# A change to a kernel

A Trainium2 kernel in raw Bass. Each change is traced through the code before it is run; then its result is given, and at the end why.

## The inputs

From the reference program:

~~~python
D_MODEL = 1024
BATCH = 1
SEQ = 256
DEPTH = 1
CHUNK = 64
ATTN_HEADS = 8
ATTN_KV_HEADS = 2
HEAD_DIM = 64
ATTN_WIDTH = ATTN_HEADS * HEAD_DIM
KV_WIDTH = ATTN_KV_HEADS * HEAD_DIM
ATTN_SCALE = HEAD_DIM ** -0.5
IDX_HEADS = 4
IDX_DIM = 64
IDX_ROPE_DIM = 32
IDX_SCALE = (IDX_HEADS ** -0.5) * (IDX_DIM ** -0.5)
IDX_TOPK_MAX = 256
QUERY_BLOCK = 128
POOL_GROUPS = 4
POOL_WINDOWS = (2, 4, 8, 16)
POOL_WIDTH = 512
POOL_GROUP_DIM = POOL_WIDTH // POOL_GROUPS
N_EXPERTS = 32
TOP_K = 4
EXPERT_DIM = D_MODEL
SWIGLU_ALPHA = 1.702
SWIGLU_LIMIT = 7.0
EXPERT_BLOCK = 256
ROPE_THETA = 10000.0
NORM_EPS = 1e-6
IN_SPLITS = (ATTN_WIDTH, KV_WIDTH, KV_WIDTH, IDX_HEADS * IDX_DIM, IDX_DIM, IDX_HEADS, POOL_WIDTH, D_MODEL, D_MODEL)
IN_WIDTH = ATTN_WIDTH + 2 * KV_WIDTH + IDX_HEADS * IDX_DIM + IDX_DIM + IDX_HEADS + POOL_WIDTH + 2 * D_MODEL
kernel_name = "hybrid_dsa_pool_moe_block"
_drawn_inputs = setup_inputs
def setup_inputs(seed: int = 0) -> dict:
    key = jax.random.key(seed)
    ks = jax.random.split(key, 24)
    L = DEPTH
    def normal(k, shape, scale):
        return jax.random.normal(k, shape, jnp.float32) * scale
    x = normal(ks[0], (BATCH, SEQ, D_MODEL), 1.0)
    offsets = jax.random.randint(ks[1], (BATCH, 1), 0, 16, dtype=jnp.int32) * CHUNK
    positions = jnp.arange(SEQ, dtype=jnp.int32)[None, :] + offsets
    return {
        "x": x,
        "positions": positions,
        "norm1_g": 1.0 + normal(ks[2], (L, D_MODEL), 0.05),
        "w_in": normal(ks[3], (L, D_MODEL, IN_WIDTH), D_MODEL ** -0.5),
        "q_norm_g": 1.0 + normal(ks[4], (L, HEAD_DIM), 0.05),
        "k_norm_g": 1.0 + normal(ks[5], (L, HEAD_DIM), 0.05),
        "idx_k_norm_g": 1.0 + normal(ks[6], (L, IDX_DIM), 0.05),
        "idx_k_norm_b": normal(ks[7], (L, IDX_DIM), 0.05),
        "w_branch_attn": normal(ks[8], (L, ATTN_WIDTH, D_MODEL), ATTN_WIDTH ** -0.5),
        "pool_mix_w": normal(ks[9], (L, POOL_GROUPS, POOL_GROUP_DIM, POOL_GROUP_DIM), POOL_GROUP_DIM ** -0.5),
        "pool_scale": 1.0 + normal(ks[10], (L, POOL_WIDTH), 0.05),
        "w_branch_pool": normal(ks[11], (L, POOL_WIDTH, D_MODEL), POOL_WIDTH ** -0.5),
        "w_out": normal(ks[12], (L, D_MODEL, D_MODEL), D_MODEL ** -0.5),
        "norm2_g": 1.0 + normal(ks[13], (L, D_MODEL), 0.05),
        "router_w": normal(ks[14], (L, D_MODEL, N_EXPERTS), D_MODEL ** -0.5),
        "router_b": normal(ks[15], (L, N_EXPERTS), 0.01),
        "w_gate_up": normal(ks[16], (L, N_EXPERTS, D_MODEL, 2 * EXPERT_DIM), D_MODEL ** -0.5),
        "b_gate_up": normal(ks[17], (L, N_EXPERTS, 2 * EXPERT_DIM), 0.02),
        "w_down": normal(ks[18], (L, N_EXPERTS, EXPERT_DIM, D_MODEL), EXPERT_DIM ** -0.5),
        "b_down": normal(ks[19], (L, N_EXPERTS, D_MODEL), 0.02),
    }
def setup_inputs(seed=0):
    import zlib
    import numpy as np
    out = dict(_drawn_inputs(seed))
    spreads = {}
    factors = {'q_norm_g': 2.762, 'b_gate_up': 5.549, 'b_down': 6.459}
    for name, (base, spread) in spreads.items():
        noise = np.random.default_rng([zlib.crc32(name.encode()), seed]).standard_normal(out[name].shape)
        drawn = base * np.exp(spread * noise) if base else spread * noise
        out[name] = __import__('jax').numpy.asarray(drawn.astype(out[name].dtype))
    for name, factor in factors.items():
        out[name] = (out[name] * factor).astype(out[name].dtype)
    return out
~~~

## The kernel

This version passes the check below. Parts that the changes do not touch are left out, as marked.

~~~python
import concourse.bass as bass
from concourse import mybir
from contextlib import ExitStack
P = 128
SEQ = 256
D = 1024
NB = SEQ // P
KC = D // P
HEADS, KV, HD = 8, 2, 64
IH, ID, IROPE = 4, 64, 32
CHUNK = 64
N_SEL = 64
GROUPS, PW = 4, 512
WINDOWS = (2, 4, 8, 16)
E, TOPK = 32, 4
T = 64
PAIRS = E // 2
# ... lines 18 to 24 left out
K_IDENT, K_TRI, K_ONES, K_IOTA, K_INVF = 0, 128, 256, 384, 448
K_W = 480
R_QG, R_KG, R_IG, R_IB, R_RB = 0, 64, 128, 192, 256
R_W = 288
P_G1, P_PS, P_G2 = 0, 8, 12
P_W = 20
GU_SLOTS, DN_SLOTS = 8, 2
# ... lines 32 to 34 left out
EARLY = 5
UW = 4096
HW = 2048
# ... lines 38 to 49 left out
def block_kernel(nc, x_d, pos_d, w_in, w_a, w_b, w_out, mix_d, router_d, w_gu, w_dn, b_dn,
# ... lines 51 to 56 left out
    with ctx:
        def sb(name, width, dt=f32, parts=P):
            return ctx.enter_context(nc.sbuf_tensor(name, [parts, width], dt))
        def sem(name):
            return ctx.enter_context(nc.semaphore(name))
# ... lines 62 to 66 left out
        gu_slot = [slot[s] for s in (0, 1, 6, 7, 3, 9, 4, 8)]
# ... lines 68 to 79 left out
        hT_t, siga_t, sigp_t = (scr[:, HW * j:HW * j + HW] for j in range(3))
        gu_sb, gu1_t = scr[:, 0:1024], scr[:, 1024:2048]
        actT_t, dsb = scr[:, 2048:3072], scr[:, 3072:4096]
# ... lines 83 to 89 left out
        consts = sb("consts", K_W)
        rows = sb("rows", R_W)
        cols = sb("cols", P_W)
        bgu_t = sb("bgu", E * KC * 2)
# ... lines 94 to 98 left out
        rank_t = sb("rank", NB * E)
        g2_t = sb("g2", KC)
        gat_t = sb("gates", NB * E)
        ident = consts[:, K_IDENT:K_IDENT + P]
        tri = consts[:, K_TRI:K_TRI + P]
        ones = consts[:, K_ONES:K_ONES + P]
        iota = consts[:, K_IOTA:K_IOTA + T]
        invf = consts[:, K_INVF:K_INVF + 32]
# ... lines 107 to 121 left out
        gate_t = [[xn_t[:, :], ptb[:, 0:HW]], [half[4], half[5]]]
        wo = [v3(slot[5][:, :], 4), v3(slot[2][:, :], 4)]
        out_w = [wo[0][:, :, 0:512], wo[0][:, :, 512:1024], wo[1][:, :, 0:512], wo[1][:, :, 512:1024]]
        out_t1, out_s1, out_u = v3(xn_t[:, :], 4), v3(sigp_t[:, 0:512], 4), sigp_t[:, 512:1024]
# ... lines 126 to 137 left out
        gu1 = gu1_t.rearrange("p (c g s) -> p c g s", c=KC, g=2)
        actT = [v3(actT_t[:, 512 * e:512 * e + 512], KC) for e in range(2)]
        sg, up1 = v3(gu_sb[:, 0:512], KC), v3(gu_sb[:, 512:1024], KC)
        sel = selb.rearrange("p (b e s) -> p b e s", b=NB, e=2)
# ... lines 142 to 148 stand in the diff
        GATE_BANKS = [[bank[j] for j in (2, 3, 4, 5)], [bank[j] for j in (0, 1, 2, 3)]]
        TB = [bank[6], bank[7]]
        SUM = [[bank[4], bank[0]], [bank[5], bank[1]]]
        GB, DB, TU, XY, SB = bank[0:2], bank[2], [bank[3], bank[6]], bank[4:6], bank[7]
# ... lines 153 to 158 left out
        gu_in = [sem(f"gu_in{s}") for s in range(GU_SLOTS)]
        gu_used = [sem(f"gu_used{s}") for s in range(GU_SLOTS)]
        dn_in = [sem(f"dn_in{j}") for j in range(DN_SLOTS)]
        dn_used = [sem(f"dn_used{j}") for j in range(DN_SLOTS)]
        bgu_in, g2_in, turned_ready, turned_read = sem("bgu_in"), sem("g2_in"), sem("turned_ready"), sem("turned_read")
# ... lines 164 to 166 left out
        rw_in, bd_in = sem("rw_in"), sem("bd_in")
# ... lines 168 to 174 left out
        roped = sem("roped")
        relu_ready, relu_used = sem("relu_ready"), sem("relu_used")
        mixedT_ready = sem("mixedT_ready")
        att_masked, att_exp, prob_ready = sem("att_masked"), sem("att_exp"), sem("prob_ready")
        merged_ready, x2_ready = sem("merged_ready"), sem("x2_ready")
# ... lines 180 to 186 stand in the diff
        gu_done = [gu_used[3], gu_used[7]]
# ... lines 188 to 195 stand in the diff
        d_done, d_copied = dn_used[1], sem("d_copied")
        JOBS = ["T0", "T1", "S", "X0", "X1", "Y0", "Y1", "Y2", "Y3"]
        done = {j: sem(f"{j}_done") for j in JOBS}
        read = {j: sem(f"{j}_read") for j in JOBS}
        groups = [(C_K, 290), (C_K + 290, 290), (C_Q, 512), (C_POOL, 512),
                  (C_GA, 512), (C_GA + 512, 512), (C_GP, 512), (C_GP + 512, 512)]
        def pre_unit_src(u):
            if u < 16:
                c0, n = groups[u // 2]
                k0 = 4 * (u % 2)
                return w_in[k0 * P:(k0 + 4) * P, c0:c0 + n].rearrange("(k p) n -> p k n", p=P), n * 4
# ... lines 207 to 209 left out
        def gu_src(e, i):
            return w_gu[bass.ds(e * D + i * 2 * P, 2 * P), :].rearrange("(p k) n -> p (k n)", k=2)
# ... lines 212 to 227 left out
        def _(sp):
            def unit_free(u):
                if u < 8 and u % 2 == 1:
                    sp.wait_ge(job_ready, u + 1)
                elif u < 8:
                    sp.wait_ge(unit_used[u], 1)
                elif u < 16:
                    sp.wait_ge(prod_done, N_PROD * (u // 4 - 1))
                elif u in LAST_OF_BRANCH:
# ... lines 237 to 239 left out
            def pre_unit(u):
# ... lines 241 to 245 left out
                elif u >= HALVES:
# ... lines 247 to 250 left out
            def load_gu(i, e):
                sp.dma_start(gu_slot[i][:, :], gu_src(e, i % 4)).then_inc(gu_in[i], 16)
# ... lines 253 to 258 left out
            first = v3(half[0][:, 0:w], 4)
            for h in range(2):
                sp.dma_start(x[:, 0, 512 * h:512 * h + 512], x_d[0:P, 512 * h:512 * h + 512]).then_inc((x_in[0], x_rest)[h], 16)
                sp.dma_start(first[:, 2 * h:2 * h + 2, :], src[:, 2 * h:2 * h + 2, :]).then_inc((weights_begun, unit_in[0])[h], 16)
# ... lines 263 to 267 left out
            sp.sem_inc(gu_in[3], 16)
# ... lines 269 to 283 left out
            sp.dma_start(early[0], gu_src(0, 3)[:, 0:HW]).then_inc(early_in[0], 16)
# ... lines 285 to 287 left out
            def gates_a(expert, used, first=0, end=4):
                for i in range(first, end):
                    sp.wait_ge(gu_used[i], used)
                    load_gu(i, expert)
            def gates_b(expert, used, first=0, end=4):
                for i in range(first, end):
                    sp.wait_ge(gu_used[4 + i], used)
                    load_gu(4 + i, expert + 1)
# ... lines 296 to 299 left out
            def downs_b(expert, used):
                for j in range(DN_SLOTS):
                    sp.wait_ge(dn_used[j], used)
# ... lines 303 to 314 stand in the diff
                gates_a(2 * p, p, 0, ahead)
                downs_a(2 * p - 2, 2 * p - 1)
                gates_a(2 * p, p, ahead, 4)
                gates_b(2 * p, p, 0, ahead)
                downs_b(2 * p - 2, 2 * p)
                gates_b(2 * p, p, ahead, 4)
            sp.wait_ge(n_ready, 1)
            n = sp.value_load(n_t[0:1, 0:1], min_val=PAIRS, max_val=4 * PAIRS)
            downs_a(2 * EARLY - 2, 2 * EARLY - 1)
            with sp.Fori(EARLY - 1, n - 1) as it:
                here, q, q2, q3 = sp.snap(2 * ((it + 1) % PAIRS)), sp.snap(it + 1), sp.snap(2 * it + 2), sp.snap(2 * it + 3)
                gates_a(here, q)
                downs_b(sp.snap(2 * (it % PAIRS)), q2)
                gates_b(here, q)
                downs_a(here, q3)
            last = sp.snap(n + 0)
            sp.wait_ge(gu_used[0], last)
            sp.dma_start(gu_slot[0][:, :], dn_src(E - 1, 0)).then_inc(last_in[0], 16)
            sp.wait_ge(gu_used[1], last)
            for r in range(2):
                sp.dma_start(gu_slot[1][:, HW * r:HW * r + HW], dn_src(E - 1, 1)[:, HW * r:HW * r + HW]).then_inc(last_in[1 + r], 16)
# ... lines 336 to 341 left out
        def _(pool_e):
            pool_e.wait_ge(unit_in[0], 16)
            pool_e.dma_start(consts[:, P:K_W], consts_d[:, P:K_W]).then_inc(small_in, 16)
            pool_e.dma_start(rows[:, :], rows_d.to_broadcast([P, R_W])).then_inc(small_in, 16)
            pool_e.dma_start(posi[:, :], pos_d).then_inc(small_in, 16)
            pool_e.wait_ge(unit_in[2], 16)
            pool_e.dma_start(bands_t, bands_d).then_inc(late_in, 16)
            pool_e.dma_start(mixw, mix_d.rearrange("g c d -> c g d")).then_inc(late_in, 16)
            pool_e.dma_start(bgu_t[:, :], bgu_d).then_inc(bgu_in, 16)
            for k in range(2):
# ... lines 352 to 362 stand in the diff
                act.wait_ge(ms_ready, which)
                nc.scalar.activation(small[:, col:col + n], small[:, col:col + n], ACT.Sqrt).then_inc(root_ready, 1)
            act.dma_start(ident, consts_d[:, 0:P]).then_inc(ident_in, 16)
            act.dma_start(cols[:, :], cols_d).then_inc(cols_in, 16)
            for s in (*gu_copied, act_ready, d_copied, d_copied, read["T0"], read["T1"], read["S"]):
# ... lines 368 to 378 left out
            def job(j, dst):
                for b in range(NB):
# ... lines 381 to 383 left out
                    nc.scalar.activation(dst[:, b, :], src, ACT.Copy, scale=small[:, 128 + b:129 + b]).then_inc(job_read, 1)
            def copy_p1(g, gate):
                act.wait_ge(prod_done, N_PROD * g + 1)
                nc.scalar.activation(gate[:, 0, 0:512], GATE_BANKS[g][0][:, :], ACT.Copy).then_inc(p1_copied, 1)
            def gate_rest(g, gate, b, half, count):
                act.wait_ge(prod_read, N_SUM * g + count)
                t = gate[:, b, 512 * half:512 * half + 512]
                nc.scalar.activation(t, t, ACT.Sigmoid, scale=small[:, 128 + b:129 + b]).then_inc(gate_done, 1)
            def tcopy(j, dst, n=BANK, func=ACT.Copy):
# ... lines 393 to 408 left out
            tcopy(TJ_KI, kiT_t[:, :], SEQ)
# ... lines 410 to 441 left out
            nc.scalar.activation(out_u, bank[0][:, :], ACT.Copy).then_inc(p1_copied, 1)
            tcopy(TJ_M + 2, hT[:, 0:4, P:2 * P])
            for b in range(NB):
# ... lines 445 to 448 left out
                act.wait_ge(xn_ready, NB + 2 * b + 1)
                nc.scalar.activation(xn[:, b, :], x[:, b, :], ACT.Copy, scale=small[:, 128 + b:129 + b]).then_inc(xn_ready, 1)
            for b in range(NB):
# ... lines 452 to 459 stand in the diff
                nc.scalar.activation(gu_sb[:, 0:512], GB[0][:, :], ACT.Copy).then_inc(gu_copied[0], 1)
            def sigmoid(count):
                act.wait_ge(clipped, count)
                nc.scalar.activation(sg, gu1[:, :, 0, :], ACT.Sigmoid, scale=ALPHA).then_inc(sig_ready, 1)
            def copy_d(e, count):
                act.wait_ge(d_done, count)
                nc.scalar.activation(dsb[:, 512 * e:512 * e + 512], DB[:, :], ACT.Copy).then_inc(d_copied, 1)
            def pair(q, q1, q2, q3, last):
                act.wait_ge(done["S"], q)
                nc.scalar.activation(selgT, SB[:, :], ACT.Copy).then_inc(read["S"], 1)
                copy_gu(1, q, q2)
                sigmoid(q2)
                copy_d(0, q2)
                if not last:
                    copy_gu(0, q1, q3)
                    sigmoid(q3)
                    copy_d(1, q3)
            copy_gu(0, 1, 1)
            sigmoid(1)
# ... lines 479 to 485 stand in the diff
            nc.scalar.activation(dsb[:, 512:1024], DB[:, :], ACT.Copy).then_inc(last_copied, 1)
            for b in range(NB):
                act.wait_ge(sum_done, 2 * b + 1)
                nc.scalar.activation(x[:, b, 0:512], SUM[b][0][:, :], ACT.Copy).then_inc(out_ready[0], 1)
        @block.vector
        def _(dve):
# ... lines 492 to 502 left out
            def gained(j, c0, b, gain):
                dve.wait_ge(t_ready, j + 1)
                g = cols[:, gain + c0:gain + c0 + 4].unsqueeze(2).to_broadcast([P, 4, P])
                V.tensor_tensor(hT[:, c0:c0 + 4, b * P:b * P + P], v3(TB[j % 2][:, :], 4), g, ALU.mult).then_inc(t_read[j % 2], 1)
            for j in range(4):
                dve.sem_inc(read[f"Y{j}"], 3)
# ... lines 509 to 553 left out
            q4 = qq.rearrange("p b (h n) -> p b h n", h=HEADS)
# ... lines 555 to 592 left out
            rope(k4, [kdup[:, :, :, 0:64], kdup[:, :, :, 64:128]], KV, 32, 1).then_inc(roped, 1)
            dve.wait_ge(roped, 1)
# ... lines 595 to 600 left out
            V.tensor_copy(kd4[:, :, 1, IROPE:], ki3[:, :, IROPE:]).then_inc(roped, 1)
            dve.wait_ge(roped, 2)
            rope(qi4, [qi4], IH, 16, 2).then_inc(roped, 1)
            dve.wait_ge(roped, 3)
# ... lines 605 to 611 left out
            rope(q4, [q4], HEADS, 32, 1).then_inc(roped, 1)
            dve.wait_ge(roped, 4)
# ... lines 614 to 654 left out
            for b in range(NB):
                nk = P * (b + 1)
                per = BANK // nk
                first = TJ_S0 if b == 0 else TJ_S1
                if b == 1:
                    dve.wait_ge(t_ready, TJ_X + 4)
                for j in range(HEADS // per):
                    dve.wait_ge(t_ready, first + j + 1)
                    h0 = 4 * (j // 2) + j % 2 if b == 1 else j
                    V.scalar_tensor_tensor(out=att[b][:, h0:h0 + 2 * per - 1:2, :], in0=v3(TB[(first + j) % 2][:, :], per),
                                           scalar=SCALE, in1=pen[:, b, 0:nk].unsqueeze(1).to_broadcast([P, per, nk]),
                                           op0=ALU.mult, op1=ALU.add).then_inc(t_read[(first + j) % 2], 1)
# ... lines 667 to 674 left out
            def take_pooled(j):
                dve.wait_ge(t_ready, TJ_POOL + j + 1)
                V.tensor_tensor(pooledT[:, 2 * j:2 * j + 2, :], v3(TB[(TJ_POOL + j) % 2][:, :], 2),
                                cols[:, P_PS + 2 * j:P_PS + 2 * j + 2].unsqueeze(2).to_broadcast([P, 2, SEQ]),
# ... lines 679 to 705 left out
            def out_part(i):
# ... lines 707 to 717 left out
                elif i >= 2:
# ... lines 719 to 742 left out
                V.tensor_tensor(out, a, b, op).then_inc(out_sums_ready, 1)
            def out_add(*which):
                x11, x12, x21, x22 = x[:, 0, 0:512], x[:, 0, 512:1024], x[:, 1, 0:512], x[:, 1, 512:1024]
                u4 = sigp_t[:, 0:512]
# ... lines 747 to 761 stand in the diff
                dve.wait_ge(xn_ready, NB + 2 * b + 1)
                root_and_reciprocal(128 + b, 1, 1.0 / D, 4 + b)
                j = TJ_R[b]
                dve.wait_ge(t_ready, j + 1)
                V.scalar_tensor_tensor(out=lgp[:, b, 0:E], in0=TB[j % 2][:, 0:E], scalar=small[:, 128 + b:129 + b],
                                       in1=rows[:, R_RB:R_RB + E], op0=ALU.mult, op1=ALU.add).then_inc(t_read[j % 2], 1)
                dve.wait_ge(t_read[j % 2], j // 2 + 1)
                step(V.max(out=tops[:, 8 * b:8 * b + 8], in_=lgp[:, b, 0:E]))
                step(V.memset(tops[:, 8 * b + TOPK:8 * b + 8], PAD))
                step(V.match_replace(out=rwork[:, b, :], in_to_replace=tops[:, 8 * b:8 * b + 8], in_values=lgp[:, b, :], imm_value=REPL))
                V.tensor_scalar(msk[:, b, :], rwork[:, b, 0:E], -3.395e38, None, ALU.is_lt).then_inc(chosen_ready, 1)
                V.tensor_scalar(small[:, 190 + b:191 + b], tops[:, 8 * b:8 * b + 1], -1.0, None, ALU.mult).then_inc(lg_ready, 1)
                dve.wait_ge(chosen_ready, b + 1)
            for i in range(3):
                out_sum(i)
# ... lines 777 to 792 stand in the diff
            V.tensor_copy(first_cnt, TB[j % 2][:, P:P + E])
            V.tensor_scalar(first_off, TB[j % 2][:, P:P + E], BIG_RANK, None, ALU.add).then_inc(t_read[j % 2], 1)
            dve.wait_ge(t_read[j % 2], j // 2 + 1)
# ... lines 796 to 799 left out
            out_add(10)
# ... lines 801 to 805 left out
            V.tensor_tensor(rank[:, 1, :], TB[j % 2][:, 0:E], notm[:, 1, :], ALU.add).then_inc(t_read[j % 2], 1)
# ... lines 807 to 812 left out
            V.tensor_tensor(first_cnt, TU[0][:, 0:E], first_cnt, ALU.add).then_inc(count_read, 1)
# ... lines 814 to 821 left out
            def make_gates():
# ... lines 823 to 826 left out
                V.tensor_tensor(gat, gex, small[:, 220:222].unsqueeze(2).to_broadcast([P, NB, E]), ALU.mult).then_inc(gates_ready, 1)
                dve.wait_ge(gates_ready, 1)
            def take_xgT(count):
                for h in range(2):
                    dve.wait_ge(done[f"X{h}"], count)
                    g = g2_t[:, 4 * h:4 * h + 4].unsqueeze(2).to_broadcast([P, 4, P])
                    V.tensor_tensor(xgT[:, 4 * h:4 * h + 4, :], v3(XY[h][:, :], 4), g, ALU.mult).then_inc(read[f"X{h}"], 1)
            def scale_gates(p, sels, made, made2, turned):
                dve.wait_ge(sel_ready, sels)
                if turned is not None:
                    dve.wait_ge(done["S"], turned)
                for b in range(NB):
                    g = gat[:, b, bass.ds(2 * p, 2)].unsqueeze(2).unsqueeze(2).to_broadcast([P, 2, 2, T])
# ... lines 840 to 845 left out
                dve.wait_ge(done["X1"], made)
# ... lines 847 to 849 left out
            def swiglu(e, expert, cnt, cnt1):
                for h in range(2):
                    dve.wait_ge(done[f"T{h}"], cnt)
                    bias = bgu[:, bass.ds(expert, 1), 4 * h:4 * h + 4, :].rearrange("p e c g -> p (e c) g")
                    V.tensor_tensor(gu1[:, 4 * h:4 * h + 4, :, :], v4(TU[h][:, :], 4, 2),
                                    bias.unsqueeze(3).to_broadcast([P, 4, 2, T]), ALU.add).then_inc(read[f"T{h}"], 1)
                for h in range(2):
                    dve.wait_ge(read[f"T{h}"], cnt1)
# ... lines 858 to 867 left out
            def add_to_x(count):
                for j in range(4):
                    b, h = j // 2, j % 2
                    dve.wait_ge(done[f"Y{j}"], count)
                    V.tensor_tensor(x[:, b, 512 * h:512 * h + 512], XY[h][:, :], x[:, b, 512 * h:512 * h + 512],
                                    ALU.add).then_inc(read[f"Y{j}"], 1)
            def pair(here, after, after2, sels, q, q1, q2, q3, q4, first, last):
                if not first:
                    add_to_x(q2)
                copy_gu(1, q)
                if not last:
                    take_xgT(q1)
                swiglu(1, 2 * here + 1, q2, q3)
                if not last:
                    add_to_x(q3)
                    copy_gu(0, q1)
                    swiglu(0, 2 * after, q3, q4)
                    scale_gates(after, sels, q1, q4, q)
                    make_sel(after2)
# ... lines 887 to 892 left out
            dve.wait_ge(turned_ready, 1)
            V.tensor_copy(bgu_t[:, :].rearrange("p (e j k g) -> p e j k g", e=E, j=2, k=4),
                          DB[:, :].rearrange("p (k e j g) -> p e j k g", k=4, e=E, j=2)).then_inc(turned_read, 1)
            dve.wait_ge(turned_read, 1)
# ... lines 897 to 907 left out
        def _(pe):
            MM = nc.tensor.matmul
            for j in range(DN_SLOTS):
                pe.sem_inc(dn_used[j], 1)
            for j in range(4):
                pe.sem_inc(done[f"Y{j}"], 2)
# ... lines 914 to 920 left out
            def transposes(j, srcs):
                dst = t_job(j)
                for k, s in enumerate(srcs):
                    ins = nc.tensor.transpose(dst[:, k * P:k * P + P], s, ident)
# ... lines 925 to 933 left out
            def free_banks(j):
                if j == BJ_WB:
                    pe.wait_ge(prod_read, N_SUM)
                elif j == BJ_WB + 1:
                    pe.wait_ge(prod_read, N_SUM + 5)
                elif j == BJ_WA:
                    pe.wait_ge(prod_read, 2 * N_SUM)
                elif j >= 3:
                    pe.wait_ge(job_read, 2 * (j - 2))
            def projection(j, between=None, under={}):
                free_banks(j)
                n = groups[j][1]
                for half in range(2):
# ... lines 947 to 952 left out
                    for b in range(NB):
                        for k in range(4):
# ... lines 955 to 959 left out
                            ins = MM(bank[PAIR[j][b]][:, 0:n], hT[:, kc, b * P:b * P + P], w[:, k, :],
                                     start=kc == 0, stop=kc == KC - 1)
                            if between is not None and (half, b, k) == (0, 0, 2):
                                between()
                        if between is not None and (half, b) == (0, 0):
                            short_read(pe, TJ_X + 3)
                        elif between is not None and (half, b) == (0, 1):
# ... lines 967 to 971 left out
            def branch(b, j0, u0, nk, lhs, between=()):
                j = j0 + b
                free_banks(j)
                for k in range(nk):
                    for at, call in between:
# ... lines 977 to 980 left out
                    for h in range(2):
                        ins = MM(bank[PAIR[j][h]][:, :], lhs[:, k, b * P:b * P + P], w[:, k % 2, 512 * h:512 * h + 512],
# ... lines 983 to 988 left out
            for _ in range(4):
                MM(bank[5][:, 0:256], zeros[:, 0:P], zeros, start=True, stop=True)
            pe.wait_ge(ident_in, 16)
            def turn_x(b):
# ... lines 993 to 1006 stand in the diff
            for j in range(1, 4):
                projection(j)
            def turn_k():
                pe.wait_ge(roped, 1)
                transposes(TJ_K, [kdup[:, b, kv, :] for b in range(NB) for kv in range(KV)])
            def turn_qi():
                pe.wait_ge(roped, 3)
# ... lines 1014 to 1016 left out
            def index_scores(b):
# ... lines 1018 to 1021 left out
                for i in range(2):
                    for par in range(2):
                        r = 64 * par
                        ins = MM(dst[par][:, i * nk:i * nk + nk], qiT[r:r + 64, i, b * P:b * P + P], kiT_t[r:r + 64, 0:nk],
# ... lines 1026 to 1028 left out
            def turn_q(b):
                pe.wait_ge(roped, 4)
                transposes(TJ_Q + b, [qq[:, b, P * g:P * g + P] for g in range(4)])
            def scores(b, pair):
# ... lines 1033 to 1035 left out
                j = (TJ_S0, TJ_S1)[b] + 2 * pair
                dst = [t_job(j + par) for par in range(2)]
                for i in range(per):
                    for par in range(2):
                        h = 4 * pair + par + 2 * i
                        r = 64 * par
                        ins = MM(dst[par][:, i * nk:i * nk + nk], qT[r:r + 64, h // 2, b * P:b * P + P], kT[r:r + 64, h // 4, 0:nk],
# ... lines 1043 to 1049 left out
            def mix(j):
# ... lines 1051 to 1053 left out
                for i in range(2):
                    g = 2 * j + i
                    MM(dst[:, i * SEQ:i * SEQ + P], pool[:, 0, g * P:g * P + P], bands[:, g, 0, :], start=True, stop=True)
                    MM(dst[:, i * SEQ + P:(i + 1) * SEQ], pool[:, 0, g * P:g * P + P], bands[:, g, 1, :], start=True, stop=False)
                    ins = MM(dst[:, i * SEQ + P:(i + 1) * SEQ], pool[:, 1, g * P:g * P + P], bands[:, g, 2, :], start=False, stop=True)
                ins.then_inc(t_ready, 1)
            def pooled(j):
                short_read(pe, TJ_MIX + 2)
                dst = t_job(TJ_POOL + j)
                for i in range(2):
                    g = 2 * j + i
                    ins = MM(dst[:, i * SEQ:(i + 1) * SEQ], mixw[:, g, :], mixedT[:, g, :], start=True, stop=True)
                ins.then_inc(t_ready, 1)
            def attended(b):
                short_read(pe, TJ_P1 + 4)
                dst = t_job(TJ_O + b)
                for kv in range(KV):
                    for par in range(2):
                        for kb in range(b + 1):
                            h0 = 4 * kv + par
                            ins = MM(dst[64 * par:64 * par + 64, kv * 2 * P:(kv + 1) * 2 * P],
# ... lines 1075 to 1135 left out
            def router(b, g, last):
# ... lines 1137 to 1143 left out
                for k in range(4):
                    ins = MM(TB[j % 2][:, 0:E], hT[:, 4 * g + k, 0:P], rw[:, 4 * g + k, :],
                             start=not last and k == 0, stop=last and k == 3)
                if last:
                    ins.then_inc(t_ready, 1)
            def ranks(b):
                pe.wait_ge(chosen_ready, b + 1)
                dst = t_job(TJ_RANK[b])
                if b == 0:
                    MM(dst[:, 0:E], tri, msk[:, b, :], start=True, stop=True)
                    MM(dst[:, P:P + E], ones, msk[:, b, :], start=True, stop=True).then_inc(t_ready, 1)
                else:
                    MM(dst[:, 0:E], tri, msk[:, b, :], start=True, stop=True).then_inc(t_ready, 1)
                    MM(TU[0][:, 0:E], ones, msk[:, b, :], start=True, stop=True).then_inc(count_ready, 1)
            def gather_first(h):
                pe.wait_ge(sel_ready, 1)
                pe.wait_ge(xn_ready, 2 * NB)
                for k in range(4):
                    c0 = (4 * h + k) // 2 * 2 * P + k % 2
                    MM(XY[h][:, k * P:k * P + P], xn[:, 0, c0:c0 + 2 * P - 1:2], selb[:, 0:P], start=k == 0, stop=False)
            def gather_rest():
                pe.wait_ge(sel_ready, 2)
                pe.wait_ge(xn_ready, 3 * NB)
                for h in range(2):
                    for k in range(4):
                        c0 = (4 * h + k) // 2 * 2 * P + k % 2
                        ins = MM(XY[h][:, k * P:k * P + P], xn[:, 1, c0:c0 + 2 * P - 1:2], selb[:, P:2 * P], start=False, stop=k == 3)
                    ins.then_inc(done[f"X{h}"], 1)
            def out_projection(under):
# ... lines 1173 to 1175 left out
                def product(i, acc, lhs, rhs):
                    for k in range(4):
                        for call in under.get(4 * i + k, ()):
                            call()
                        ins = MM(acc[:, :], lhs[:, k, :], rhs[:, k, :], start=k == 0, stop=k == 3)
# ... lines 1181 to 1203 left out
                            22: [lambda: turn_x2(0, (1,))], 24: [lambda: router(0, 1, True)],
                            26: [lambda: turn_x2(1, (1,))], 27: [lambda: ranks(0)]})
            router(1, 1, False)
            turn_x2(1, (0,))
# ... lines 1208 to 1236 stand in the diff
            def scatter_a(b, q1, q3, q4, with_bias):
                if b == 0:
                    pe.wait_ge(d_copied, q3)
# ... lines 1240 to 1253 stand in the diff
                    for b in range(NB):
                        src = selgb[b][:, e * P:e * P + P]
                        ins = nc.tensor.transpose(SB[:, SEQ * e + b * P:SEQ * e + b * P + P], src, ident)
                ins.then_inc(done["S"], 1)
            def gate_up(e, landed, copied, taken, between, first=False):
                for h in range(2):
                    pe.wait_ge(gu_copied[h], copied)
                for k in range(KC):
# ... lines 1262 to 1268 stand in the diff
                        if k % 2 == 0:
                            pe.wait_ge(gu_in[s], landed)
                        w = gu_slot[s][:, HW * (k % 2):HW * (k % 2) + HW]
                    for h in range(2):
                        for g in range(2):
                            c0 = D * g + 512 * h
                            ins = MM(GB[h][T * g:T * g + T, :], xgT[:, k, T * e:T * e + T],
# ... lines 1276 to 1283 stand in the diff
            def turn(copied, freed):
                for h in range(2):
                    pe.wait_ge(gu_copied[h], copied)
                    pe.wait_ge(read[f"T{h}"], freed)
                    for k in range(4):
                        c0 = 512 * h + k
                        ins = nc.tensor.transpose(TU[h][:, k * P:k * P + P], gu_sb[:, c0:c0 + 4 * P - 3:4], ident)
                    ins.then_inc(done[f"T{h}"], 1)
            def down(e, j, landed, acted, copied):
# ... lines 1293 to 1296 left out
                for k in range(4):
                    c = 4 * j + k
                    for h in range(2):
                        ins = MM(DB[T * h:T * h + T, :], actT[e][:, c, :],
                                 v3(dn_slot[j][:, :], 4)[:, k, 512 * h:512 * h + 512], start=c == 0, stop=c == KC - 1)
                ins.then_inc(dn_used[j], 1)
            def x_in_sums(added):
                for j in range(4):
                    pe.wait_ge(read[f"Y{j}"], added)
                for b in range(NB):
                    MM(SUM[b][0][:, :], ident, x[:, b, 0:512], start=True, stop=False)
            def add_to_sums(e, b, turned, copied):
                if e == 0:
                    pe.wait_ge(read["S"], turned)
                    pe.wait_ge(d_copied, copied)
                for h in range(2):
                    ins = MM(SUM[b][h][:, :], selgT[T * h:T * h + T, SEQ * e + b * P:SEQ * e + b * P + P],
                             dsb[T * h:T * h + T, 512 * e:512 * e + 512], start=e == 0 and h == 1, stop=e == 1)
                    if e == 1:
                        ins.then_inc(sum_done, 1)
            def last_down(last_acted):
                pe.wait_ge(act_ready, last_acted)
                pe.wait_ge(d_copied, last_acted)
                for c in range(KC):
                    if c % 4 == 0 or c == 6:
                        pe.wait_ge(last_in[(0, 1, 2)[c // 4 + c // 6]], 16)
                    for h in range(2):
# ... lines 1324 to 1347 stand in the diff
                    add_to_sums(0, 0, q1, q3)
                else:
                    down(1, 0, dn_b, q3, q3)
# ... lines 1351 to 1368 stand in the diff
def constant_tables():
    import numpy as np
    t = np.zeros((P, K_W), np.float32)
    t[:, K_IDENT:K_IDENT + P] = np.eye(P)
    t[:, K_TRI:K_TRI + P] = np.triu(np.ones((P, P)), 1)
# ... lines 1374 to 1376 left out
    bands = np.zeros((GROUPS, SEQ, SEQ), np.float32)
    for g, w in enumerate(WINDOWS):
        for s in range(SEQ):
# ... lines 1380 to 1384 left out
def kernel(**inputs):
# ... lines 1386 to 1390 left out
    consts, bands = constant_tables()
    rows = np.concatenate([a[k].reshape(-1) for k in ("q_norm_g", "k_norm_g", "idx_k_norm_g", "idx_k_norm_b", "router_b")])
    cols = np.concatenate([a["norm1_g"].reshape(KC, P).T, a["pool_scale"].reshape(GROUPS, P).T,
                           a["norm2_g"].reshape(KC, P).T], axis=1)
    bgu = a["b_gate_up"].reshape(E, 2, KC, P).transpose(3, 0, 2, 1).reshape(P, E * KC * 2)
    arrays = {
        "x": a["x"].reshape(SEQ, D), "positions": a["positions"].reshape(NB, P).T, "w_in": a["w_in"].reshape(D, IN_W),
        "w_branch_attn": a["w_branch_attn"].reshape(512, D), "w_branch_pool": a["w_branch_pool"].reshape(512, D),
        "w_out": a["w_out"].reshape(D, D), "pool_mix_w": a["pool_mix_w"].reshape(GROUPS, P, P),
        "router_w": a["router_w"].reshape(D, E), "w_gate_up": a["w_gate_up"].reshape(E * D, 2 * D),
        "w_down": a["w_down"].reshape(E * D, D), "b_down": a["b_down"].reshape(E, D),
        "consts": consts, "bands": bands, "rows": rows.reshape(1, R_W), "cols": cols, "bgu": bgu,
# ... lines 1403 to 1406 left out
    out = nc.dram_tensor("out_dram", (SEQ, D), mb.dt.float32, kind="ExternalOutput").ap()
    block_kernel(nc, *args, out)
    r = run_bass_kernel_spmd(nc, [arrays], core_ids=[0])
    return r.results[0]["out_dram"].reshape(1, SEQ, D)
~~~

## The check

Each version is built for the chip and then run in the instruction-level simulator with its race detector on. The run must end, and the outputs must be finite and agree with the reference within bounds. A version can fail by a data race, a semaphore race, a deadlock, NaN or inf, wrong values, a read of memory that it has not written, or a refusal by the build. The simulator fills memory that was never written with NaN and refuses most reads of bytes that still belong to an earlier tile.

## Change 1, to the kernel above

~~~diff
--- before.py
+++ after.py
@@ -142,7 +142,7 @@
         selg = [t.rearrange("p (e d s) -> p e d s", e=2, d=2) for t in selgb]
         rank, gat = v3(rank_t[:, :], NB), v3(gat_t[:, :], NB)
         bgu = bgu_t[:, :].rearrange("p (e c g) -> p e c g", e=E, c=KC)
-        bd_sb, gatesT = dsb[0:2 * E, 512:1024], consts[0:2 * E, K_TRI:K_TRI + SEQ]
+        bd_sb, gatesT = rows[:, 0:256], consts[:, K_TRI:K_TRI + SEQ]
         rw = v3(selgT[:, 0:KC * E], KC)
         bank = [ctx.enter_context(nc.psum_tensor(f"bank{j}", [P, BANK], f32)) for j in range(8)]
         PAIR = [(0, 1), (2, 3), (4, 5), (0, 1), (4, 5), (0, 1), (2, 3), (4, 5)]
@@ -180,7 +180,7 @@
         lg_ready, ex_ready, gates_ready = sem("lg_ready"), sem("ex_ready"), sem("gates_ready")
         n_ready = sem("n_ready")
         chosen_ready = sem("chosen_ready")
-        gatesT_ready, gatesT_read = sem("gatesT_ready"), sem("gatesT_read")
+        gatesT_ready, gatesT_read, bias_part = sem("gatesT_ready"), sem("gatesT_read"), sem("bias_part")
         out_done = sem("out_done")
         count_ready, count_read = sem("count_ready"), sem("count_read")
         sel_ready, selg_ready, rank_down = sem("sel_ready"), sem("selg_ready"), sem("rank_down")
@@ -188,8 +188,8 @@
         gu_copied = [sem(f"gu_copied{h}") for h in range(2)]
         clipped = sem("clipped")
         last_in = [sem(f"last_in{r}") for r in range(3)]
-        first_used, first_in = sem("first_used"), sem("first_in")
-        early_in, early_used = [sem(f"early_in{k}") for k in range(2)], sem("early_used")
+        first_used, first_in = [sem(f"first_used{e}") for e in range(2)], [sem(f"first_in{e}") for e in range(2)]
+        early_in = [sem(f"early_in{k}") for k in range(2)]
         last_copied, sum_done, out_ready = sem("last_copied"), sem("sum_done"), [sem(f"out_ready{h}") for h in range(2)]
         sig_ready, act_ready = sem("sig_ready"), sem("act_ready")
         up_ready, prod_ready = sem("up_ready"), sem("prod_ready")
@@ -303,12 +303,15 @@
                     load_dn(j, expert + 1)
             sp.wait_ge(t_ready, TJ_R[1] + 1)
             sp.dma_start(early[1], gu_src(0, 3)[:, HW:UW]).then_inc(early_in[1], 16)
-            sp.wait_ge(first_used, 1)
-            sp.dma_start(gu_slot[0][:, 0:HW], gu_src(2, 0)[:, 0:HW]).then_inc(first_in, 16)
-            sp.wait_ge(gu_used[0], 1)
-            sp.dma_start(gu_slot[0][:, HW:UW], gu_src(2, 0)[:, HW:UW]).then_inc(gu_in[0], 16)
+            def first_slot(e):
+                sp.wait_ge(first_used[e], 1)
+                sp.dma_start(gu_slot[4 * e][:, 0:HW], gu_src(2 + e, 0)[:, 0:HW]).then_inc(first_in[e], 16)
+                sp.wait_ge(gu_used[4 * e], 1)
+                sp.dma_start(gu_slot[4 * e][:, HW:UW], gu_src(2 + e, 0)[:, HW:UW]).then_inc(gu_in[4 * e], 16)
+            first_slot(0)
             gates_a(2, 1, 1, 3)
-            gates_b(2, 1)
+            first_slot(1)
+            gates_b(2, 1, 1, 4)
             downs_b(0, 2)
             for p in range(2, EARLY):
                 ahead = EARLY - p
@@ -352,11 +355,12 @@
                 for m in range(2):
                     pool_e.dma_start(g2_t[64 * m:64 * m + 64, k:KC:2],
                                      cols_d[k:P:2, P_G2 + m:P_G2 + KC:2], allow_slow_non_contiguous=True).then_inc(g2_in, 16)
+            pool_e.wait_ge(roped, 4)
+            for j in range(4):
+                c0 = 512 * (j % 2) + 256 * (j // 2)
+                pool_e.dma_start(bd_sb[E * j:E * j + E, :], b_dn[:, c0:c0 + 256]).then_inc(bd_in, 16)
             pool_e.wait_ge(merged_ready, NB)
             pool_e.dma_start(rw, router_d.rearrange("(k p) e -> p k e", p=P)).then_inc(rw_in, 16)
-            pool_e.wait_ge(early_used, 1)
-            for h in range(2):
-                pool_e.dma_start(bd_sb[E * h:E * h + E, :], b_dn[:, 512 * h:512 * h + 512]).then_inc(bd_in, 16)
         @block.scalar
         def _(act):
             def root(col, n, which):
@@ -452,8 +456,6 @@
                 act.wait_ge(lg_ready, b + 1)
                 nc.scalar.activation(rex[:, b, :], lgp[:, b, 0:E], ACT.Exp,
                                      bias=small[:, 190 + b:191 + b]).then_inc(ex_ready, 1)
-            act.wait_ge(gatesT_ready, 1)
-            nc.scalar.activation(gatesT, SB[0:2 * E, 0:SEQ], ACT.Copy).then_inc(gatesT_read, 1)
             def copy_gu(e, through, acted):
                 act.wait_ge(gu_done[e], through)
                 act.wait_ge(act_ready, acted)
@@ -479,7 +481,12 @@
             pair(1, 2, 2, 3, False)
             act.wait_ge(n_ready, 1)
             n = act.value_load(n_t[0:1, 0:1], min_val=PAIRS, max_val=4 * PAIRS)
-            with act.Fori(1, n - 1) as it:
+            with act.Fori(1, EARLY - 1) as it:
+                pair(act.snap(it + 1), act.snap(it + 2), act.snap(2 * it + 2), act.snap(2 * it + 3), False)
+            act.wait_ge(gatesT_ready, 1)
+            nc.scalar.activation(gatesT, SB[:, 0:SEQ], ACT.Copy).then_inc(gatesT_read, 1)
+            pair(EARLY, EARLY + 1, 2 * EARLY, 2 * EARLY + 1, False)
+            with act.Fori(EARLY, n - 1) as it:
                 pair(act.snap(it + 1), act.snap(it + 2), act.snap(2 * it + 2), act.snap(2 * it + 3), False)
             pair(n, None, act.snap(2 * n), act.snap(2 * n + 1), True)
             act.wait_ge(d_done, act.snap(2 * n + 1))
@@ -747,15 +754,15 @@
                 p2, p6, p5, p3, p7, p4 = (bank[k][:, :] for k in (1, 3, 2, 4, 5, 0))
                 for i in which:
                     product, out, a, b = [(1, x11, out_u, x11), (2, x11, p2, x11), (4, out_u, p6, out_u), (4, u4, p5, out_u),
-                                          (4, x12, u4, x12), (4, x22, u4, x22), (5, x12, p3, x12), (6, x22, p7, x22),
-                                          (6, out_u, p7, out_u), (6, x21, out_u, x21), (7, x21, p4, x21)][i]
+                                          (4, x12, u4, x12), (4, x22, u4, x22), (4, x21, out_u, x21), (5, x12, p3, x12),
+                                          (6, x22, p7, x22), (6, x21, p7, x21), (7, x21, p4, x21)][i]
                     dve.wait_ge(prod_done, OUT_PROD + product)
                     if i == 0:
                         dve.wait_ge(p1_copied, 3)
                     else:
                         dve.wait_ge(out_added, i)
                     V.tensor_tensor(out, a, b, ALU.add).then_inc(out_added, 1)
-                    if i in (1, 6, 7, 10):
+                    if i in (1, 7, 8, 10):
                         dve.wait_ge(out_added, i + 1)
                         dve.sem_inc(x2_ready, 1)
             def choose(b):
@@ -777,16 +784,16 @@
             out_add(0, 1)
             out_sum(3)
             out_part(3)
-            out_add(2, 3, 4, 5)
+            out_add(2, 3)
             gained(TJ_H2[0][0], 0, 0, P_G2)
-            out_add(6)
+            out_add(4, 5, 6, 7)
             gained(TJ_H2[0][1], 4, 0, P_G2)
             step(V.memset(lgp[:, :, E:E + 8], PAD))
-            out_add(7)
+            out_add(8)
             choose(0)
             step(V.tensor_scalar(notm[:, 0, :], msk[:, 0, :], -BIG_RANK, BIG_RANK, ALU.mult, ALU.add))
             gained(TJ_H2[1][1], 4, 0, P_G2)
-            out_add(8, 9)
+            out_add(9)
             j = TJ_RANK[0]
             dve.wait_ge(t_ready, j + 1)
             step(V.tensor_tensor(rank[:, 0, :], TB[j % 2][:, 0:E], notm[:, 0, :], ALU.add))
@@ -993,14 +1000,15 @@
                 for g in range(2):
                     pe.wait_ge(x_rest if (b, g) == (0, 1) else x_in[b], 16)
                     transposes(TJ_X + 2 * b + g, [x[:, b, (4 * g + k) * P:(4 * g + k + 1) * P] for k in range(4)])
-            def turn_biases():
+            def turn_biases(ks):
                 pe.wait_ge(bgu_in, 16)
-                for k in range(4):
+                for k in ks:
                     for g in range(4):
                         ins = MM(DB[32 * g:32 * g + 32, k * P:k * P + P], ident[:, k::4],
                                  bgu_t[:, :].rearrange("p (e j c g) -> p e j c g", e=E, j=2, c=4)[:, :, :, g, :],
                                  start=True, stop=True)
-                ins.then_inc(turned_ready, 1)
+                if 3 in ks:
+                    ins.then_inc(turned_ready, 1)
             turn_x(0)
             short_read(pe, TJ_X + 1)
             projection(0, lambda: turn_x(1))
@@ -1208,29 +1216,41 @@
             gather_first(0)
             router(1, 0, True)
             gather_first(1)
+            turn_biases((0, 1))
             ranks(1)
-            def gather(count, freed):
+            turn_biases((2, 3))
+            def gather(count, freed, pieces=((0, (0, 1, 2, 3)), (1, (0, 1, 2, 3)))):
                 pe.wait_ge(sel_ready, count)
-                for h in range(2):
+                for h, ks in pieces:
                     pe.wait_ge(read[f"Y{2 + h}"], freed)
-                for h in range(2):
-                    for k in range(4):
+                for h, ks in pieces:
+                    for k in ks:
                         c0 = (4 * h + k) // 2 * 2 * P + k % 2
                         for b in range(NB):
                             ins = MM(XY[h][:, k * P:k * P + P], xn[:, b, c0:c0 + 2 * P - 1:2], selb[:, b * P:b * P + P],
                                      start=b == 0, stop=b == NB - 1)
-                    ins.then_inc(done[f"X{h}"], 1)
-            def gates_turned():
+                        if k == 3:
+                            ins.then_inc(done[f"X{h}"], 1)
+            def gates_turned(count):
                 pe.wait_ge(gates_ready, 1)
+                pe.wait_ge(read["S"], count)
                 for b in range(NB):
-                    for h in range(2):
-                        ins = MM(SB[E * h:E * h + E, b * P:b * P + P], gat[:, b, :], ident, start=True, stop=True)
+                    for j in range(4):
+                        ins = MM(SB[E * j:E * j + E, b * P:b * P + P], gat[:, b, :], ident, start=True, stop=True)
                 ins.then_inc(gatesT_ready, 1)
             def scatter(e, b, freed, with_bias=False):
                 for h in range(2):
                     pe.wait_ge(read[f"Y{h}"] if b == 1 else read[f"X{h}"] if e == 0 else read[f"Y{2 + h}"], freed)
-                    if with_bias:
-                        MM(XY[h][:, :], gatesT[E * h:E * h + E, b * P:b * P + P], bd_sb[E * h:E * h + E, :], start=True, stop=False)
+                if with_bias:
+                    for r in range(2):
+                        if r == 1:
+                            pe.wait_ge(bias_part, b + 1)
+                        for h in range(2):
+                            j = 2 * r + h
+                            ins = MM(XY[h][:, 256 * r:256 * r + 256], gatesT[E * j:E * j + E, b * P:b * P + P],
+                                     bd_sb[E * j:E * j + E, :], start=r == 0, stop=False)
+                        if r == 0:
+                            ins.then_inc(bias_part, 1)
                 for h in range(2):
                     MM(XY[h][:, :], selgT[T * h:T * h + T, SEQ * e + b * P:SEQ * e + b * P + P],
                        dsb[T * h:T * h + T, 512 * e:512 * e + 512], start=not with_bias, stop=True).then_inc(done[f"Y{2 * b + h}"], 1)
@@ -1240,14 +1260,16 @@
                     pe.wait_ge(read["S"], q1)
                     if with_bias:
                         pe.wait_ge(gatesT_read, 1)
-                        pe.wait_ge(bd_in, 32)
+                        pe.wait_ge(bd_in, 64)
                 scatter(0, b, q1 if b == 0 else q4, with_bias)
             def scatter_b(b, q, q2, q3):
                 if b == 0:
                     pe.wait_ge(d_copied, q2)
                     pe.wait_ge(read["S"], q)
                 scatter(1, b, q2 if b == 0 else q3)
-            def gates_by_slot(count, count2):
+            def gates_by_slot(count, count2, with_bias):
+                if with_bias:
+                    pe.wait_ge(gatesT_read, 1)
                 pe.wait_ge(selg_ready, count2)
                 pe.wait_ge(read["S"], count)
                 for e in range(2):
@@ -1262,7 +1284,7 @@
                     s = 4 * e + k // 2
                     if e == 0 and k % 4 == 0:
                         pe.wait_ge(read[f"X{k // 4}"], taken)
-                    if first and k >= 6:
+                    if first and e == 0 and k >= 6:
                         pe.wait_ge(early_in[k - 6], 16)
                         w = early[k - 6]
                     else:
@@ -1276,8 +1298,8 @@
                                      w[:, c0:c0 + 512], start=k == 0, stop=k == KC - 1)
                     if k % 2 == 1:
                         ins.then_inc(gu_used[s], 1)
-                    if first and k in (0, 6):
-                        ins.then_inc(first_used if k == 0 else early_used, 1)
+                    if first and k == 0:
+                        ins.then_inc(first_used[e], 1)
                     for at, call in between:
                         if k == at:
                             call()
@@ -1324,24 +1346,33 @@
                         ins = MM(DB[T * h:T * h + T, :], actT[1][:, c, :],
                                  v3(gu_slot[c // 4][:, :], 4)[:, c % 4, 512 * h:512 * h + 512], start=c == 0, stop=c == KC - 1)
                 ins.then_inc(dn_used[1], 1)
-            def pair(count, turn_no, first, last):
+            def pair(count, turn_no, first=False, last=False, with_bias=False):
                 q, q1 = count(turn_no + 0), count(turn_no + 1)
                 q2, q3, q4 = count(2 * turn_no), count(2 * turn_no + 1), count(2 * turn_no + 2)
                 in1, in2 = count(16 * turn_no), count(16 * turn_no + 16)
                 dn_a, dn_b = count(32 * turn_no), count(32 * turn_no + 16)
-                between = [(4, lambda: gates_by_slot(q, q2))]
-                if not first:
+                between = [(4, lambda: gates_by_slot(q, q2, with_bias))]
+                if with_bias:
+                    between = [(2, lambda: gates_turned(q))] + between
+                if first:
+                    between = [(0, lambda: turn(q2, q))] + between
+                else:
                     between = [(1, lambda: scatter_b(0, q, q2, q3)), (3, lambda: scatter_b(1, q, q2, q3))] + between
                 if last:
                     between.append((6, lambda: x_in_sums(q3)))
-                else:
+                elif not first:
                     between.append((6, lambda: gather(count(turn_no + 2), q3)))
-                gate_up(1, in1, q2, None, between)
+                gate_up(1, in1, q2, None, between, first=first)
+                if first:
+                    pe.wait_ge(turned_read, 1)
                 down(0, 0, dn_a, q2, q2)
                 turn(q3, q2)
                 down(0, 1, dn_a, q2, q2)
+                if first:
+                    gather(3, q3, ((0, (2, 3)), (1, (0, 1, 2, 3))))
+                    pe.wait_ge(first_in[0], 16)
                 if not last:
-                    gate_up(0, in2, q3, q1, [(1, lambda: scatter_a(0, q1, q3, q4, first)), (3, lambda: scatter_a(1, q1, q3, q4, first))])
+                    gate_up(0, in2, q3, q1, [(1, lambda: scatter_a(0, q1, q3, q4, with_bias)), (3, lambda: scatter_a(1, q1, q3, q4, with_bias))])
                 if last:
                     add_to_sums(0, 1, q1, q3)
                     last_down(q3)
@@ -1351,18 +1382,20 @@
                     turn(q4, q3)
                     down(1, 1, dn_b, q3, q3)
             gather_rest()
-            gate_up(0, 16, 1, 1, [(3, gates_turned), (5, turn_biases)], first=True)
+            gate_up(0, 16, 1, 1, [], first=True)
+            gather(3, 3, ((0, (0, 1)),))
             short_read(pe, TJ_RANK[1] + 1)
             pe.wait_ge(count_read, 1)
-            turn(2, 1)
-            pe.wait_ge(turned_read, 1)
-            pe.wait_ge(first_in, 16)
-            pair(int, 1, True, False)
+            pair(int, 1, first=True)
+            pe.wait_ge(first_in[1], 16)
             pe.wait_ge(n_ready, 1)
             n = pe.value_load(n_t[0:1, 0:1], min_val=PAIRS, max_val=4 * PAIRS)
-            with pe.Fori(2, n) as it:
-                pair(pe.snap, it, False, False)
-            pair(pe.snap, n, False, True)
+            with pe.Fori(2, EARLY) as it:
+                pair(pe.snap, it)
+            pair(int, EARLY, with_bias=True)
+            with pe.Fori(EARLY + 1, n) as it:
+                pair(pe.snap, it)
+            pair(pe.snap, n, last=True)
             pe.wait_ge(last_copied, 1)
             for b in range(NB):
                 add_to_sums(1, b, None, None)
~~~

### Trace

1. Hunks in diff order.
 - `bd_sb` moves from `dsb` to `rows[:, 0:256]`; `gatesT` grows to 128 partitions of consts columns 128 to 383.
 - New semaphore `bias_part`; `first_used` and `first_in` become pairs; `early_used` goes.
 - SP: `first_slot(e)` refills slots 0 and 4 by halves.
 - Pool: four bias DMAs after `roped` 4, `bd_in` now 64.
 - ACT: the `gatesT` copy moves before `pair(EARLY, ...)`, and the loop splits.
 - DVE: the `out_add` list and calls are reordered.
 - PE: `turn_biases(ks)` moves earlier (bank 2); `gather` takes pieces (banks 4, 5); `gates_turned` (bank 7) and the bias in `scatter` move to pair 5; `gate_up(1)` gets `first`; the pair loop splits.

2. Who still needs rows 0 to 255? They hold the q, k and index gains and biases; the router bias starts at `R_RB` = 256. The printed later read is `rows[:, R_RB:R_RB + E]`, outside the range. The gains precede rope, and the fourth `roped` comes from `rope(q4, ...)`, after the k and index work on DVE. Pool waits for 4 before overwriting. The gain lines themselves are left out.

3. `gatesT` covers `tri` and `ones`, columns 128 to 383; `iota` at 384 is clear. The printed readers of `tri` and `ones` are `ranks(0)` and `ranks(1)` on PE. ACT writes after `gatesT_ready`, raised by a later PE matmul. The Trainium skill (TensorE) states that matmuls complete in program order, so those reads are over.

4. Bias layout: j=0..3 gives c0 = 0, 512, 256, 768. In `scatter`, j = 2r + h and the output is `XY[h]` columns 256r, that is model column 512h + 256r. These agree. `bd_in` receives 4 × 16 = 64, the waited value.

5. Accumulation: r=0 has `start=True`, which clears the bits of the whole bank; r=1 then writes columns 256 to 511 with `start=False` onto clear bits and overwrites. The `selgT` product over 512 columns uses `start=not with_bias` = False and adds. The values are right.

6. Can two row tiles write one bank at once? r=0 uses rows 0 and 32, r=1 rows 64 and 96, into the same two banks. The Trainium skill (PSUM) says different row tiles of one tiling mode collide. `pe.wait_ge(bias_part, b + 1)` separates them: the count is 1 after b=0 and 2 after b=1, and it sits on the last r=0 matmul.

7. The next neighbour is `selgT` h=0, rows 0 to 63 into `XY[0]`, following the 32-row bias tile on rows 64 to 95 there. That changes from a 32-row to a 64-row tile, and the skill's measured collision concerns tiles of one mode. The old code too put rows 32 to 63 and then 64 to 127 into `XY[1]`, though with an overlapping matmul between them. The printed text does not settle mixed modes, so this stays a small risk.

8. Bank 7 in pair 5: `gates_turned(5)` waits `read["S"]` 5, meaning pair 4's selector was copied out. ACT runs pair 1, then loop it=1..3 (q=2..4), then waits `gatesT_ready`. Its pair 4 needs `gu_used[3]` 5 and `dn_used[1]` 9, both raised in PE pair 4. `gates_by_slot` at k=4 waits `gatesT_read`, then writes bank 7. ACT resumes with q=5, then it=5..n-2 gives q=6..n-1, then n. PE runs 1, loop 2..4, 5, loop 6..n-1, n. The counts match, with no cycle.

9. `gat` is still live at pair 5: `scale_gates` reads it for every pair, and only `make_gates` is printed writing it.

10. Slot refill: gate_up e=0, k=0 raises `first_used[0]`, k=1 raises `gu_used[0]`. `gu_in[0]` has 16 plus 16 = 32 = `in2` of pair 1, and PE also waits `first_in[0]`. For slot 4, pair 1's k=0 and k=1 raise `first_used[1]` and `gu_used[4]`; pair 2 needs `in1` = 32 and PE waits `first_in[1]`. `gates_b(2, 1, 1, 4)` covers slots 5 to 7 of expert 3. SP blocks on slot 4 only before loads that follow pair 1's early gate-up, as before. Only e=0 reads `early`, so slot 7 is used properly for e=1.

11. `early_used` guarded the bias DMA into `dsb`; that DMA no longer goes there, so its wait leaves nothing uncovered.

12. `out_add`: the old x21 gained out_u + p7 and then p4; the new one gains out_u, p7 and p4 separately. x12 still gets u4 and p3, x22 u4 and p7. Signals after indices 1, 7, 8, 10 complete x11, x12, x22, x21 in the old order. Calls run 0-1, 2-3, 4-7, 8, 9, 10, so `out_added` waits match. The moved `gained` call still follows product 4, needed before it in the old order too.

13. `turn_biases` now writes bank 2 before `gather_rest`. Its earlier reader is index 3 (`p5`). `gather_first` has waited `sel_ready` 1, made from the choice, which follows `out_add(8)`; index 3 has retired through the `out_added` chain. The turned bank is held by `pe.wait_ge(turned_read, 1)` before the first `down`. Nothing else on PE writes bank 2 between.

14. The early `gather(3, 3, ((0, (0, 1)),))` waits `sel_ready` 3 before `turn(2, 1)`. Does DVE make that selector before swiglu of expert 0? If after, swiglu needs `done["T0"]` from the later turn and both hang. The prologue, around the turned-bias copy, is left out; the printed dependencies of `make_sel` (done X1, given by `gather_rest`) do not need the turn. `XY[0]` itself is free: gate_up waited `read["X0"]` 1, and `read["Y2"]` starts at 3.

15. The rest of that gather: no scatter or other product touches bank 4 between, and `done["X0"]` fires only at k=3, once. DVE's `take_xgT(2)` waits for it after its `copy_gu(1)`; PE before it needs `act_ready` 2, `gu_copied` 3 and `read["T"]` 2, all earlier on DVE and ACT. No cycle shows. `selb` is not rewritten until X1 counts 2.

16. The moved `turn(q2, q)` at k=0 = `turn(2, 1)`: gu_sb is rewritten only behind `done["T0"]` and `done["T1"]`, which this turn raises. `count_read` still precedes it, covering bank 3.

17. No printed line gives a certain fault. The riskiest access is the four-tile bias product, closed between its halves by `bias_part`; the unseen DVE prologue behind the early gather is the other doubt. The forecast is that the version runs through with right values.

Verdict before the run: it passes the check (chance of passing: 77 in 100).

### Result

The version passed the check. It also gave the right result on a Trainium2 chip.

## Why change 1 passed

A near version failed with a data race:

~~~text
PsumBankConflict: PSUM bank conflict (core 0): PE WRITE(bank4) and the earlier PE WRITE(bank4) both use PSUM bank 4, partitions 0-31, and nothing orders them: the earlier instruction is PE instruction #1071 and engine PE is only synchronized with PE instructions through #1062. PSUM collision: two Tensor Engine matmuls from different row tiles (stationary operands at SBUF partitions 0 and 32, tiling mode 32x128) write the same PSUM bank quadrant (partitions 0-127 and 0-127) without ordering. The PE array runs different row tiles of one tiling mode concurrently; on trn2 this is NRT error 1004 (PSUM_COLLISION) at 4 or more fp32 columns per matmul and silently wrong sums at 1-2 columns.
[cut]
~~~

From that version to this one:

~~~diff
--- before.py
+++ after.py
@@ -181,5 +181,5 @@
         n_ready = sem("n_ready")
         chosen_ready = sem("chosen_ready")
-        gatesT_ready, gatesT_read = sem("gatesT_ready"), sem("gatesT_read")
+        gatesT_ready, gatesT_read, bias_part = sem("gatesT_ready"), sem("gatesT_read"), sem("bias_part")
         out_done = sem("out_done")
         count_ready, count_read = sem("count_ready"), sem("count_read")
@@ -358,5 +358,6 @@
             pool_e.wait_ge(roped, 4)
             for j in range(4):
-                pool_e.dma_start(bd_sb[E * j:E * j + E, :], b_dn[:, 256 * j:256 * j + 256]).then_inc(bd_in, 16)
+                c0 = 512 * (j % 2) + 256 * (j // 2)
+                pool_e.dma_start(bd_sb[E * j:E * j + E, :], b_dn[:, c0:c0 + 256]).then_inc(bd_in, 16)
             pool_e.wait_ge(merged_ready, NB)
             pool_e.dma_start(rw, router_d.rearrange("(k p) e -> p k e", p=P)).then_inc(rw_in, 16)
@@ -1241,9 +1242,14 @@
                 for h in range(2):
                     pe.wait_ge(read[f"Y{h}"] if b == 1 else read[f"X{h}"] if e == 0 else read[f"Y{2 + h}"], freed)
-                    if with_bias:
-                        for r in range(2):
-                            j = 2 * h + r
-                            MM(XY[h][:, 256 * r:256 * r + 256], gatesT[E * j:E * j + E, b * P:b * P + P],
-                               bd_sb[E * j:E * j + E, :], start=r == 0, stop=False)
+                if with_bias:
+                    for r in range(2):
+                        if r == 1:
+                            pe.wait_ge(bias_part, b + 1)
+                        for h in range(2):
+                            j = 2 * r + h
+                            ins = MM(XY[h][:, 256 * r:256 * r + 256], gatesT[E * j:E * j + E, b * P:b * P + P],
+                                     bd_sb[E * j:E * j + E, :], start=r == 0, stop=False)
+                        if r == 0:
+                            ins.then_inc(bias_part, 1)
                 for h in range(2):
                     MM(XY[h][:, :], selgT[T * h:T * h + T, SEQ * e + b * P:SEQ * e + b * P + P],
~~~

The easiest place to break was the bias product in `scatter`, which now cuts four 32-row stationary slices from `gatesT`, starting at partitions 0, 32, 64 and 96, and writes them into `XY[0]` (bank 4) and `XY[1]` (bank 5).

The near version used `j = 2 * h + r`. For h=0 that sent the tiles at partitions 0 and 32 into bank 4 back to back with no wait between. The message names exactly this: PE against PE, bank 4, stationary operands at partitions 0 and 32, tiling mode 32x128. It does not quote the instructions, so the pair is likely r=0 and r=1 of h=0.

The rule comes from the message and from the PSUM page of the Trainium skill, which agree: different row tiles of one tiling mode must not write one PSUM bank quadrant without ordering.

The passing version uses `j = 2 * r + h`, so the two tiles of a half go to different banks. `pe.wait_ge(bias_part, b + 1)` holds the second half until the last first-half matmul completes, 1 for b=0 and 2 for b=1. By the skill, matmuls complete in order, so the earlier one into bank 4 is finished too.

The DMA's `c0 = 512 * (j % 2) + 256 * (j // 2)` moves the biases to match, so the sums stay right.

The trace in hindsight. Step 6 decided it: it named the row-tile collision and closed it with `bias_part`, the line that the near version lacked; step 4 checked the column remap, 0, 512, 256, 768.

Step 7 left open the move from a 32-row bias tile to the 64-row `selgT` tile in `XY[0]`; the simulator accepted this order and the chip run gave the right result. Step 14 rested on a left-out vector prologue for `sel_ready` 3; the run ended, so that hang did not occur. Steps 2, 13 and 15 also leaned on left-out lines, for the gain reads, for how `sel_ready` follows the choice and for where `make_sel` waits.

To carry over. When a small-K matmul is split into more row tiles, list for each PSUM bank quadrant the start partitions of the stationary operands that write it, and check that a completion wait or an explicit drain separates different row tiles of one tiling mode. When the tile order is remapped, check that the loads of the other operand follow it.
